# A change to a kernel

A Trainium2 kernel in raw Bass. Each change is traced through the code before it is run; then its result is given, and at the end why.

## The inputs

From the reference program:

~~~python
D_MODEL = 1024
BATCH = 1
SEQ = 256
DEPTH = 2
CHUNK = 64
HEAD_DIM = 64
N_Q_HEADS = 8
N_KV_HEADS = 2
ATTN_WIDTH = N_Q_HEADS * HEAD_DIM
KV_WIDTH = N_KV_HEADS * HEAD_DIM
WINDOW = 128
WINDOW_CHUNKS = WINDOW // CHUNK
ROPE_DIM = HEAD_DIM // 4
ROPE_THETA = 500000.0
CONV_WIDTH = D_MODEL // 2
CONV_KERNEL = 31
SSM_WIDTH = D_MODEL // 2
SSM_GROUP = 16
SSM_GROUPS = SSM_WIDTH // SSM_GROUP
SSM_STATE = 64
N_BRANCH = 3
D_FF = -(-8 * D_MODEL // (3 * 256)) * 256
EPS = 1e-6
DT_MIN = 1e-3
DT_MAX = 1e-1
NEG_INF = -1e30
OFF_K = ATTN_WIDTH
OFF_V = OFF_K + KV_WIDTH
OFF_CA = OFF_V + KV_WIDTH
OFF_CB = OFF_CA + CONV_WIDTH
OFF_SU = OFF_CB + CONV_WIDTH
OFF_G = OFF_SU + SSM_WIDTH
IN_WIDTH = OFF_G + N_BRANCH * D_MODEL
kernel_name = "hybrid_swa_conformer_s5_adaln_trunk"
~~~

The reference program's inputs, by name, type and shape:

~~~text
x: float32 [1, 256, 1024]
c: float32 [1, 1024]
positions: int32 [1, 256]
w_mod: float32 [2, 1024, 6144]
b_mod: float32 [2, 6144]
norm1_g: float32 [2, 1024]
w_in: float32 [2, 1024, 5376]
attn_sinks: float32 [2, 8]
w_attn_o: float32 [2, 512, 1024]
conv_dw_w: float32 [2, 31, 512]
conv_dw_b: float32 [2, 512]
conv_ln_g: float32 [2, 512]
conv_ln_b: float32 [2, 512]
conv_pw_w: float32 [2, 512, 1024]
ssm_a_re: float32 [2, 32, 64]
ssm_a_im: float32 [2, 32, 64]
ssm_log_dt: float32 [2, 32]
ssm_b_re: float32 [2, 32, 64, 16]
ssm_b_im: float32 [2, 32, 64, 16]
ssm_c_re: float32 [2, 32, 16, 64]
ssm_c_im: float32 [2, 32, 16, 64]
ssm_d: float32 [2, 512]
ssm_glu_a: float32 [2, 512, 1024]
ssm_glu_b: float32 [2, 512, 1024]
w_out: float32 [2, 1024, 1024]
norm2_g: float32 [2, 1024]
w_ffn_in: float32 [2, 1024, 5632]
w_ffn_out: float32 [2, 2816, 1024]
final_norm_g: float32 [1024]
~~~

## The kernel

This version passes the check below. Parts that the changes do not touch are left out, as marked.

~~~python
from contextlib import ExitStack
import numpy as np
import concourse.bass as bass
from concourse import mybir
ALU = mybir.AluOpType
ACT = mybir.ActivationFunctionType
F32 = mybir.dt.float32
F32R = mybir.dt.float32r
I32 = mybir.dt.int32
AX_X = mybir.AxisListType.X
P = 128
D = 1024
T = 256
DEPTH = 2
DK = D // P
HEAD = 64
NQ = 8
# ... lines 18 to 20 left out
TAPS = 31
PAD = TAPS - 1
CW = 512
CT = CW // P
ST = 16
GROUP = 16
# ... lines 27 to 39 left out
C2 = float(np.float32(np.round((TWO_PI - C1) * 2**22) / 2**22))
C3 = float(np.float32(TWO_PI - C1 - C2))
# ... lines 42 to 50 stand in the diff
        names += [("fg", n), ("fu", n)]
        if n:
            names += [("fo", n - 1)]
    return names + [("fo", FK // 2 - 1)]
NAMES = block_names()
NB = len(NAMES)
AT = {name: i for i, name in enumerate(NAMES)}
N_UNITS = {"ao": 2, "cp": 2, "gla": 2, "glb": 2}
UNIT0 = [sum(N_UNITS.get(NAMES[j][0], 1) for j in range(i)) for i in range(NB + 1)]
# ... lines 60 to 85 stand in the diff
def mod_ends_at(l, i):
    return [3 * m[0] + m[1] for m in mods_at(l, i) if m[2] == DK - 1] if i >= 0 else []
def used(mi):
    return (mi // NB) * UNITS + UNIT0[mi % NB + 1]
def plan_loads():
    items = [("mod", 0, 0, k) for k in range(DK)]
# ... lines 92 to 95 left out
    count, slot_of, landed, after = [0] * N_RAW, {}, {}, {}
    owner = [None] * N_RAW
    for n, item in enumerate(items):
# ... lines 99 to 119 left out
def trunk(nc, A, out):
    with ExitStack() as ctx:
        def sb(name, shape, dt=F32):
            return ctx.enter_context(nc.sbuf_tensor(name, shape, dt))
        def sem(name):
            return ctx.enter_context(nc.semaphore(name))
        bank = [ctx.enter_context(nc.psum_tensor(f"bank{n}", [P, 512], F32)) for n in range(8)]
        b_mod, b_y = bank[2], bank[3]
        b_bu = [bank[4], bank[5]]
        b_s, b_t = bank[6], bank[7]
# ... lines 130 to 142 left out
        prod = [sb(f"prod{n}", [P, 4, T]) for n in range(2)]
# ... lines 144 to 146 left out
        yc = sb("yc", [P, CT, T])
        qT = h[:, 0:4, :]
        kT = sb("kT", [P, T])
        vv = sb("vv", [P, 3, P])
        rtmp = m[:, 0:2, :]
        pr = h[:, 4:6, :].rearrange("p a b -> p (a b)").rearrange("p (t k) -> p t k", t=4)
        pT = h[:, 6:8, :].rearrange("p a b -> p (a b)").rearrange("p (t k) -> p t k", t=4)
        tmp = sb("tmp", [P, 2, T])
        rinv = sb("rinv", [P, T])
        vT = mean = rinv
        modrow = sb("modrow", [P, 512])
        cosr = sb("cosr", [P, T])
        sinr = sb("sinr", [P, T])
        iota = sb("iota", [P, T])
        ident = sb("ident", [P, P])
        ones = sb("ones", [P, P])
        rot = sb("rot", [P, P])
        consts = sb("consts", [P, 16])
        rows = prod[1][:, 0, 0:P]
        ldt = sb("ldt", [ST, 2])
        ldtr = prod[1][0:ST, 0, P:2 * P]
        taps = prod[0][0:TAPS, 0:2, :].rearrange("p a b -> p (a b)")
        vec = [sb(f"vec{l}", [P, P]) for l in range(DEPTH)]
        ldv = [sb(f"ldv{l}", [P, ST]) for l in range(DEPTH)]
        tapv = [sb(f"tapv{l}", [P, CT, TAPS]) for l in range(DEPTH)]
        sink = sb("sink", [P, DEPTH, NQ])
# ... lines 173 to 175 left out
        cact = sb("cact", [P, DK])
        cact32 = sb("cact32", [P, DK, 32])
        small = sb("small", [P, 24, ST])
        bn = yc[:, 0:2, :].rearrange("p a (s i) -> p a s i", i=GROUP)
        cn = yc[:, 2:4, :].rearrange("p a (s n) -> p a s n", n=HEAD)
# ... lines 181 to 192 left out
        posi = modrow[:, 0:T].bitcast(I32)
        s_const, s_const2, s_bc, s_x = sem("const_landed"), sem("late_const_landed"), sem("bc_landed"), sem("x_landed")
        s_rows = [sem(f"rows_landed{l}") for l in range(DEPTH)]
# ... lines 196 to 200 left out
        ldt_spread, vec_tr, vec_cp, x_tr, x_cp, silu_c, c_ready = (
            sem(n) for n in "ldt_spread vec_tr vec_cp x_tr x_cp silu_c c_ready".split())
        mod_row, mod_tr, mod_ready = (
            sem(n) for n in "mod_row mod_tr mod_ready".split())
# ... lines 205 to 209 left out
        qk_ready, rot_ready, rope_ready, vt_ready, v_ready = (
            sem(n) for n in "qk_ready rot_ready rope_ready vt_ready v_ready".split())
# ... lines 212 to 215 left out
        gate_ready, ao_read, cp_read, glsig_ready, gl_read, gl_done = (
            sem(n) for n in "gate_ready ao_read cp_read glsig_ready gl_read gl_done".split())
# ... lines 218 to 221 left out
        rope_ang, rope_sin, rope_tab, tab_ang, tab_sin, tab_ready = (
            sem(n) for n in "rope_ang rope_sin rope_tab tab_ang tab_sin tab_ready".split())
        fin_ready, fin_tr, fin_cp = (
            sem(n) for n in "fin_ready fin_tr fin_cp".split())
        w_in, w_ffn_in = A["w_in"], A["w_ffn_in"]
# ... lines 227 to 253 stand in the diff
                k4 = dst.rearrange("p (k n) -> p k n", k=4)
                if kind in ("su", "ca", "cb", "ga", "gc", "gs", "kv"):
# ... lines 256 to 266 left out
                if kind == "wo":
                    return [(k8, by_k(A["w_out"], l)[:, :, n * BC:(n + 1) * BC])]
                if kind in ("fg", "fu"):
# ... lines 270 to 287 stand in the diff
                    sp.wait_ge(s_lo[e], LO_NO[(was[1], was[2])] + 1)
                elif was:
                    sp.wait_ge(s_modused, MOD_NO[was] + 1)
                dst = raw[SLOT[item]][:, :]
                if item[0] == "mod":
                    _, l, ng, k = item
                    sp.dma_start(dst, A["w_mod"][l, k * P:(k + 1) * P, ng * MODC:(ng + 1) * MODC]).then_inc(s_land[SLOT[item]], 16)
                else:
                    for d, src in main(item[1], item[2], dst):
# ... lines 297 to 303 stand in the diff
            sp.wait_ge(s_out, 32)
        @block.tensor
        def _(pe):
            mm = nc.tensor.matmul
# ... lines 308 to 327 left out
            def mod_block(l, ng, k):
                item = ("mod", l, ng, k)
                pe.wait_ge(s_land[SLOT[item]], LANDED[item])
                if MOD_NO[item] == 0:
# ... lines 332 to 337 stand in the diff
                last.then_inc(s_modused, 1)
            def mod_columns(n):
# ... lines 340 to 343 left out
            def mean_square(n):
                if n == 0:
                    pe.wait_ge(s_const2, 16 * 5)
# ... lines 347 to 372 left out
            def ssm_out(l, pair):
# ... lines 374 to 379 left out
                for c, w in enumerate((0, 2, 2, 1)):
                    for t in (2 * pair, 2 * pair + 1):
                        r = 32 * (t % 4)
                        half = (t // 4) % 2
                        last = mm(b_y[r:r + 32, half * T:(half + 1) * T], cl[:, w, t // 4, r:r + 32], prod[t % 2][:, c, :],
# ... lines 385 to 403 stand in the diff
                j, g = divmod(r, 2)
                p = slice(g * HEAD, (g + 1) * HEAD)
                if r == 0:
                    pe.wait_ge(rope_ready, 3 * l + 3)
# ... lines 408 to 441 left out
            def conv_stat(l, n):
                if n == 0:
                    pe.wait_ge(at_lo, 4 * (l + 1))
                pe.wait_ge(conv_ready if n == 0 else csq_ready, l + 1)
                src = yc[:, :, :] if n == 0 else uc[:, :, 0:T]
                for c in range(CT):
                    last = mm(b_t[:, n * T:(n + 1) * T], ones[:, :], src[:, c, :], start=(c == 0), stop=(c == CT - 1), skip_group_check=True)
                last.then_inc(csum_ready if n == 0 else cvar_ready, 1)
            def bc_transposes(l, n):
# ... lines 451 to 458 left out
                for c in range(CT):
# ... lines 460 to 466 stand in the diff
                pe.wait_ge(s_lo[lo_engine(i)], LO_NO[(l, i)] + 1)
# ... lines 468 to 478 left out
                elif kind in ("ao", "cp", "gla", "glb"):
                    if n == 0 and kind != "gla":
                        pe.wait_ge({"ao": at_lo, "cp": c_lo, "glb": ys_lo}[kind], {"ao": 4 * (l + 1), "cp": l + 1, "glb": l + 1}[kind])
                    for half in range(2):
                        o = unit_bank(l, i, half)
                        for c in range(2):
                            cols = slice((2 * half + c) * P, (2 * half + c + 1) * P)
                            for k in range(4):
# ... lines 487 to 493 stand in the diff
                    if n == 0:
                        pe.wait_ge(cstd_ready, l + 1)
                    for c in range(DK):
# ... lines 497 to 500 left out
                                         n == 0 and k == 0 and c % 2 == 0, n == NF - 1 and k == 1)
# ... lines 502 to 508 stand in the diff
                    for c in range(2):
                        for k in range(DK):
# ... lines 511 to 572 stand in the diff
                for k in range(DK):
# ... lines 574 to 590 left out
        def _(act):
            step = Steps(s_act)
            fn = nc.scalar.activation
            def halves(ap):
                return ap.rearrange("p (c t) -> p c t", c=2)
# ... lines 596 to 622 left out
            def mix_hi(l, c):
                act.wait_ge(h_ready, H_PER_LAYER * l + H0["wo"] + c + 1)
                fn(hhi[:, 2 * c:2 * c + 2, :], h[:, 2 * c:2 * c + 2, :], ACT.Copy).then_inc(hhi_ready, 1)
            def mod_copy(n):
                act.wait_ge(s_modused, DK * (n + 1))
                if n:
                    act.wait_ge(mod_tr, n)
                fn(modrow[:, :], b_mod[:, :], ACT.Copy).then_inc(mod_row, 1)
            def prep(l):
                fn(small[:, 0, :], ldv[l][:, :], ACT.Exp).then_inc(prep_exp, 1)
                act.wait_ge(prep_ang, l + 1)
                fn(small[:, 3, :], small[:, 2, :], ACT.Exp).then_inc(prep_mag, 1)
                act.wait_ge(prep_arg, l + 1)
                fn(small[:, 6, :], small[:, 5, :], ACT.Sin)
                fn(small[:, 7, :], small[:, 5, :], ACT.Sin, scale=0.5).then_inc(prep_sin, 1)
            def bc_copy(l, n):
                act.wait_ge(bc_tr, 4 * l + n + 1)
                src = b_y[:, :].rearrange("p (c s) -> p c s", c=CT)
                if n < 2:
                    fn(bl[:, n], src, ACT.Copy).then_inc(bc_cp, 1)
# ... lines 643 to 647 left out
            def table(l, n):
                q = slice(4 * n, 4 * n + 4)
                act.wait_ge(tab_ang, 4 * l + n + 1)
                fn(stab[:, q, :], m[:, :, :], ACT.Sin, scale=2 * PI_LOW)
                fn(ctab[:, q, :], m[:, :, :], ACT.Sin, scale=PI_LOW).then_inc(tab_sin, 1)
            def softmax_exp(l, r):
                n = 4 * l + r
                act.wait_ge(mx_ready, n + 1)
                if n:
                    act.wait_ge(pt_ready, n)
                for t in range(4):
                    fn(pr[:, t, :], b_s[:, t * KEYS:(t + 1) * KEYS], ACT.Exp, bias=nmx[:, t:t + 1], scale=HEAD ** -0.5, accum_out=den[:, t:t + 1])
                fn(esink[:, :], esink[:, :], ACT.Exp).then_inc(ex_ready, 1)
            def probs_copy(l, r):
                act.wait_ge(pt_ready, 4 * l + r + 1)
                fn(pT[:, :, :], b_t[:, :].rearrange("p (t q) -> p t q", t=4), ACT.Copy).then_inc(pt_copied, 1)
            def att_hi(l, r):
                j, g = divmod(r, 2)
                p = slice(g * HEAD, (g + 1) * HEAD)
                act.wait_ge(pv_ready, 4 * l + r + 1)
                fn(bhi[p, :, j * P:(j + 1) * P], b_t[p, :].rearrange("p (t q) -> p t q", t=4), ACT.Copy).then_inc(at_hi, 1)
            def conv_mean(l):
                act.wait_ge(csum_ready, l + 1)
                fn(mean[:, :], b_t[:, 0:T], ACT.Copy, scale=1.0 / CW).then_inc(mean_ready, 1)
                act.wait_ge(cent_ready, l + 1)
                fn(uc[:, :, 0:T], yc[:, :, :], ACT.Square).then_inc(csq_ready, 1)
# ... lines 674 to 683 left out
            def ssm_hi(l):
                act.wait_ge(y_used, 2 * (l + 1))
                act.wait_ge(s_unit, used(l * NB + AT[("cp", 1)]))
                fn(bhi[:, :, :], ys[:, :, :], ACT.Copy).then_inc(ys_hi, 1)
            def post(l, i):
# ... lines 689 to 713 left out
                elif kind == "fg":
# ... lines 715 to 718 left out
                    fn(gate[:, a:a + 2, :], halves(b), ACT.Silu).then_inc(silu_ready, 1)
                elif kind == "fu":
                    act.wait_ge(act_ready, l * NF + n + 1)
                    if n >= 2:
# ... lines 723 to 771 stand in the diff
                    if NAMES[i][0] == "gla":
# ... lines 773 to 786 left out
        def _(dve):
            step = Steps(s_dve)
            V = nc.vector
            def then(ins):
                dve.wait_ge(s_dve, step(ins))
            def bcast(ap, n):
                return ap.rearrange("p (a o) -> p a o", o=1).to_broadcast([ap.shape[0], ap.shape[1], n])
            def rows4(ap, n):
                return ap.rearrange("p (o t) -> p o t", o=1).to_broadcast([P, n, T])
            def halves(ap):
                return ap.rearrange("p (c t) -> p c t", c=2)
# ... lines 798 to 808 left out
            def reduce_angle(dst, src, k):
                then(V.tensor_scalar(k, src, 1.0 / TWO_PI, ROUND, ALU.mult, ALU.add))
                then(V.tensor_scalar(k, k, ROUND, None, ALU.subtract))
                then(V.scalar_tensor_tensor(out=dst, in0=k, scalar=-C1, in1=src, op0=ALU.mult, op1=ALU.add))
                then(V.scalar_tensor_tensor(out=dst, in0=k, scalar=-C2, in1=dst, op0=ALU.mult, op1=ALU.add))
                then(V.scalar_tensor_tensor(out=dst, in0=k, scalar=-C3, in1=dst, op0=ALU.mult, op1=ALU.add))
                return V.tensor_scalar(dst, dst, PI_LOW, -PI_LOW, ALU.min, ALU.max)
# ... lines 816 to 846 left out
            def bc_source(l, n):
# ... lines 848 to 863 left out
                else:
# ... lines 865 to 867 left out
                    for g in range(2):
                        last = V.tensor_scalar(csrc[:, :, g * HEAD:(g + 1) * HEAD], cn[:, n - 2], consts[:, 4 + g:5 + g], None, ALU.mult)
                last.then_inc(bc_src, 1)
            def table(l, n):
                k = prod[0][:, :, :]
                if l or n:
                    dve.wait_ge(tab_sin, 4 * l + n)
                then(V.tensor_tensor(m[:, :, :], rows4(iota[:, :], 4), bcast(small[:, 9, 4 * n:4 * n + 4], T), ALU.mult))
                then(V.tensor_scalar(k, m[:, :, :], ROUND, None, ALU.add))
                then(V.tensor_scalar(k, k, ROUND, None, ALU.subtract))
                V.tensor_tensor(m[:, :, :], m[:, :, :], k, ALU.subtract).then_inc(tab_ang, 1)
            def table_cos(l, n):
                q = slice(4 * n, 4 * n + 4)
                dve.wait_ge(tab_sin, 4 * l + n + 1)
                then(V.tensor_tensor(ctab[:, q, :], ctab[:, q, :], ctab[:, q, :], ALU.mult))
                then(V.tensor_scalar(ctab[:, q, :], ctab[:, q, :], -2.0, 1.0, ALU.mult, ALU.add))
# ... lines 884 to 900 left out
            def norm(l, kind, n, s, shift):
                norm_root(n)
                h0 = H_PER_LAYER * l + H0[kind]
                for k in range(DK + 2):
# ... lines 905 to 907 left out
                    if k >= 2:
                        j = k - 2
                        dve.wait_ge(hhi_ready, h0 + j + 1)
                        V.scalar_tensor_tensor(out=hlo[:, j, :], in0=h[:, j, :], scalar=modv[:, shift + j:shift + j + 1], in1=hhi[:, j, :].bitcast(F32),
                                               op0=ALU.add, op1=ALU.subtract).then_inc(hlo_ready, 1)
            def mix_lo(l, c):
# ... lines 914 to 931 stand in the diff
                sk = sink[:, l, 4 * g:4 * g + 4]
                b = b_s[:, :].rearrange("p (t k) -> p t k", t=4)
# ... lines 934 to 940 left out
            def softmax_norm(l, r):
                dve.wait_ge(ex_ready, 4 * l + r + 1)
                then(V.tensor_tensor(den[:, :], den[:, :], esink[:, :], ALU.add))
                then(V.reciprocal(rden[:, :], den[:, :]))
                V.tensor_tensor(pr[:, :, :], pr[:, :, :], bcast(rden[:, :], KEYS), ALU.mult).then_inc(pr_ready, 1)
            def att_lo(l, r):
                j, g = divmod(r, 2)
                p = slice(g * HEAD, (g + 1) * HEAD)
                dve.wait_ge(at_hi, 4 * l + r + 1)
                V.tensor_tensor(blo[p, :, j * P:(j + 1) * P], b_t[p, :].rearrange("p (t q) -> p t q", t=4),
                                bhi[p, :, j * P:(j + 1) * P].bitcast(F32), ALU.subtract).then_inc(at_lo, 1)
# ... lines 952 to 972 left out
            def ssm_y(l, half):
                n = 2 * l + half
                dve.wait_ge(y_ready, 8 * (n + 1))
                for c in range(2):
                    k = 2 * half + c
                    last = V.scalar_tensor_tensor(out=ys[:, k, :], in0=u_ssm[:, k, :], scalar=vec[l][:, R_D + k:R_D + k + 1],
# ... lines 979 to 985 stand in the diff
                            last = V.tensor_scalar(yc[:, c, :], uc[:, c, 0:T], w, vec[l][:, R_DWB + c:R_DWB + c + 1], ALU.mult, ALU.add)
                        else:
                            dve.wait_ge(s_dve, step.n - 1)
# ... lines 989 to 993 left out
            def conv_center(l):
                dve.wait_ge(mean_ready, l + 1)
                V.tensor_tensor(yc[:, :, :], yc[:, :, :], rows4(mean[:, :], 4), ALU.subtract).then_inc(cent_ready, 1)
            def conv_norm(l):
                dve.wait_ge(cstd_ready, l + 1)
                then(V.reciprocal(mean[:, :], mean[:, :]))
                V.tensor_tensor(yc[:, :, :], yc[:, :, :], rows4(mean[:, :], 4), ALU.mult).then_inc(cnorm_ready, 1)
                dve.wait_ge(c_hi, l + 1)
                V.tensor_tensor(blo[:, :, :], yc[:, :, :], bhi[:, :, :].bitcast(F32), ALU.subtract).then_inc(c_lo, 1)
            def ssm_lo(l):
                dve.wait_ge(ys_hi, l + 1)
                V.tensor_tensor(blo[:, :, :], ys[:, :, :], bhi[:, :, :].bitcast(F32), ALU.subtract).then_inc(ys_lo, 1)
            def post(l, i):
# ... lines 1007 to 1049 left out
                elif kind == "fo" and n == NF - 1:
                    for k in range(DK):
                        if k % 2 == 0:
                            if k < DK - 2:
                                dve.wait_ge(ffn_sum, 3 * l + k // 2 + 1)
                            else:
                                dve.wait_ge(s_unit, used(l * NB + i))
                        last = V.scalar_tensor_tensor(out=x[:, k, :], in0=bank[4 + k // 2][:, (k % 2) * T:(k % 2 + 1) * T],
# ... lines 1058 to 1115 stand in the diff
                        if i in BC_AT:
# ... lines 1117 to 1123 stand in the diff
                    post(l, i)
                    if NAMES[i] == ("wo", 3):
                        norm(l, "fg", 2 * l + 1, scale2, M_SH2)
                if l + 1 < DEPTH:
                    norm(l + 1, "su", 2 * l + 2, scale1, M_SH1)
# ... lines 1129 to 1145 left out
    rot = np.zeros((P, P), np.float32)
# ... lines 1147 to 1150 left out
    iota = np.broadcast_to(np.arange(T, dtype=np.float32), (P, T))
# ... lines 1152 to 1158 left out
    A = {n: nc.dram_tensor(f"in_{n}", a.shape, mybir.dt.from_np(a.dtype), kind="ExternalInput").ap() for n, a in arrays.items()}
# ... lines 1160 to 1163 left out
~~~

## The check

Each version is built for the chip and then run in the instruction-level simulator with its race detector on. The run must end, and the outputs must be finite and agree with the reference within bounds. A version can fail by a data race, a semaphore race, a deadlock, NaN or inf, wrong values, a read of memory that it has not written, or a refusal by the build. The simulator fills memory that was never written with NaN and refuses most reads of bytes that still belong to an earlier tile.

## Change 1, to the kernel above

~~~diff
--- before.py
+++ after.py
@@ -42,9 +42,9 @@
 R_BMOD, R_N1, R_N2, R_DWB, R_LNG, R_LNB, R_D, R_ARE, R_AIM, R_FIN, R_C = 0, 48, 56, 64, 68, 72, 76, 80, 96, 112, 120
 M_SH1, M_SC1, M_G1, M_SH2, M_SC2, M_G2 = 0, 8, 16, 24, 32, 40
 def block_names():
-    names = [("su", 0), ("su", 1), ("q", 0), ("q", 1), ("kv", 0), ("cb", 0), ("ca", 0), ("cb", 1), ("ca", 1)]
+    names = [("su", 0), ("q", 0), ("q", 1), ("kv", 0), ("cb", 0), ("ca", 0), ("cb", 1), ("ca", 1)]
     names += [("ga", n) for n in range(4)] + [("ao", 0), ("ao", 1)]
-    names += [("gc", n) for n in range(4)] + [("cp", 0), ("cp", 1)]
+    names += [("gc", 0), ("gc", 1), ("gc", 2), ("su", 1), ("gc", 3), ("cp", 0), ("cp", 1)]
     names += [("gs", n) for n in range(4)] + [("glb", 0), ("gla", 0), ("glb", 1), ("gla", 1)]
     names += [("wo", n) for n in range(4)]
     for n in range(FK // 2):
@@ -60,26 +60,32 @@
 BANK0 = [sum(N_UNITS.get(NAMES[j][0], 1) for j in range(i) if NAMES[j][0] != "fo") for i in range(NB + 1)]
 UNITS, BANKS = UNIT0[NB], BANK0[NB]
 NF = FK // 2
-SSM_PAIRS = [2, 4, 6, 8, 17, 19, 21, 23]
-SSM_IN_AT = {i: n for n, i in enumerate(SSM_PAIRS)}
-SSM_OUT_AT = {i + 2: n for n, i in enumerate(SSM_PAIRS)}
-SSM_AT = {i + c: 2 * n + c for n, i in enumerate(SSM_PAIRS) for c in range(2)}
 H_PER_LAYER, H0 = 2 * DK + 4, {"su": 0, "wo": DK, "fg": DK + 4}
-ROPE_AT = AT[("cb", 0)] + 1
-ATTN_AT = {7: 0, 8: 1, 9: 2, 10: 3}
-CONV_AT = {9 + n: (n // 4, n % 4) for n in range(8)}
-CONV_NORM_AT = 17
-MOD_AT = {5 + n: (1, n) for n in range(DK)} | {14 + n: (2, n) for n in range(DK)}
-NEXT_MOD_AT = {AT[("fg", 1)] + 3 * n: (0, n) for n in range(DK)}
+SSM_PAIRS = [2, 6, 10, 14, 36, 39, 42, 45]
+SSM_IN_AT = {t: n for n, t in enumerate(SSM_PAIRS)}
+SSM_OUT_AT = {t + 4: n for n, t in enumerate(SSM_PAIRS)}
+SSM_AT = {t + 2 * c: 2 * n + c for n, t in enumerate(SSM_PAIRS) for c in range(2)}
+SSM_Y_AT = {SSM_PAIRS[4 * n + 3] + 4: n for n in range(2)}
+SSM_SPLIT_AT = SSM_PAIRS[7] + 4
+ROPE_Q_AT, ROPE_K_AT = 8, 9
+SCORES_AT = {11 + 3 * r: r for r in range(4)}
+PROBS_AT = {t + 2: r for t, r in SCORES_AT.items()}
+ATTEND_AT = {t + 3: r for t, r in SCORES_AT.items()}
+CONV_AT = {18 + n: divmod(n, 8) for n in range(16)}
+CONV_MEAN_AT, CONV_VAR_AT = 34, 36
+MOD_AT = {5 + n: (1, n) for n in range(DK)} | {15 + n: (2, n) for n in range(DK)}
 PREP_AT = AT[("fg", 1)]
-BC_AT = {PREP_AT + 1 + 2 * n: n for n in range(4)}
-TABLE_AT = {AT[("fg", 5 + n)]: n for n in range(4)}
-FIRST_TABLE_AT = {0: 2, 1: 3}
+NEXT_MOD_AT = {PREP_AT + 3 * n: (0, n) for n in range(DK)}
+BC_AT = {PREP_AT + 1 + 3 * n: n for n in range(4)}
+BC_TR_AT = {i + 2: n for i, n in BC_AT.items()}
+TABLE_AT = {PREP_AT + 13 + 4 * n: n for n in range(4)}
+FIRST_TABLE_AT = {2: 1, 5: 2, 8: 3}
 N_LOADS = {"q": 4, "ao": 2}
 N_RAW, N_HI, N_LO = 4, 3, 2
 AHEAD = 2
+LO_POOL = (3, 26)
 def lo_engine(i):
-    return "pool" if NAMES[i][0] not in ("wo", "fg", "fu", "fo") else "dve"
+    return "pool" if LO_POOL[0] <= i < LO_POOL[1] else "dve"
 def mods_at(l, i):
     found = [(l, *MOD_AT[i])] if i in MOD_AT else []
     return found + ([(l + 1, *NEXT_MOD_AT[i])] if i in NEXT_MOD_AT and l + 1 < DEPTH else [])
@@ -227,27 +233,36 @@
         def by_k(w, l):
             return w[l].rearrange("(k p) n -> p k n", p=P)
         block = ctx.enter_context(nc.Block())
+        def small_vectors(eng, l):
+            if l:
+                eng.wait_ge(vec_tr, 1)
+            for r0, n, name in ((R_BMOD, 48, "b_mod"), (R_N1, 8, "norm1_g"), (R_N2, 8, "norm2_g"), (R_DWB, 4, "conv_dw_b"),
+                                (R_LNG, 4, "conv_ln_g"), (R_LNB, 4, "conv_ln_b"), (R_D, 4, "ssm_d")):
+                eng.dma_start(rows[r0:r0 + n, :], A[name][l].rearrange("(r c) -> r c", c=P)).then_inc(s_rows[l], 16)
+            for r0, name in ((R_ARE, "ssm_a_re"), (R_AIM, "ssm_a_im")):
+                eng.dma_start(rows[r0:r0 + ST, :], A[name][l].rearrange("(s g) n -> s (g n)", g=2)).then_inc(s_rows[l], 16)
+            eng.dma_start(rows[R_FIN:R_FIN + DK, :], A["final_norm_g"].rearrange("(r c) -> r c", c=P)).then_inc(s_rows[l], 16)
+            eng.dma_start(rows[R_C:R_C + DK, :], A["c"].rearrange("b (r c) -> (b r) c", c=P)).then_inc(s_rows[l], 16)
+            eng.dma_start(ldt[:, :], A["ssm_log_dt"][l].rearrange("(s g) -> s g", g=2)).then_inc(s_rows[l], 16)
+            eng.dma_start(taps, A["conv_dw_w"][l]).then_inc(s_rows[l], 16)
+        def b_and_c(eng, l):
+            for c, name in enumerate(("ssm_b_re", "ssm_b_im")):
+                eng.dma_start(bn[:, c], A[name][l].rearrange("g n i -> (g n) i").rearrange("(s p) i -> p s i", p=P)).then_inc(s_bc, 16)
+            for c, name in enumerate(("ssm_c_re", "ssm_c_im")):
+                eng.dma_start(cn[:, c], A[name][l].rearrange("g o n -> (g o) n").rearrange("(s p) n -> p s n", p=P)).then_inc(s_bc, 16)
+        def load_x(eng):
+            for j in range(2):
+                eng.dma_start(h[:, 4 * j:4 * j + 4, :].rearrange("p a b -> p (a b)"), A["x"][0, j * P:(j + 1) * P, :]).then_inc(s_x, 16)
+        def late_constants(eng):
+            eng.dma_start(ones[:, :], A["c_ones"]).then_inc(s_const2, 16)
+            eng.dma_start(rot[:, :], A["c_rot"]).then_inc(s_const2, 16)
+            eng.dma_start(iota[:, :], A["c_iota"]).then_inc(s_const2, 16)
+            eng.dma_start(posi, A["positions"].to_broadcast([P, T])).then_inc(s_const2, 16)
+            eng.dma_start(sink[:, :, :], A["attn_sinks"].rearrange("(o l) q -> o l q", o=1).to_broadcast([P, DEPTH, NQ])).then_inc(s_const2, 16)
         @block.sync
         def _(sp):
             sp.dma_start(ident[:, :], A["c_ident"]).then_inc(s_const, 16)
             sp.dma_start(consts[:, :], A["c_small"]).then_inc(s_const, 16)
-            def small_vectors(l):
-                if l:
-                    sp.wait_ge(vec_tr, 1)
-                for r0, n, name in ((R_BMOD, 48, "b_mod"), (R_N1, 8, "norm1_g"), (R_N2, 8, "norm2_g"), (R_DWB, 4, "conv_dw_b"),
-                                    (R_LNG, 4, "conv_ln_g"), (R_LNB, 4, "conv_ln_b"), (R_D, 4, "ssm_d")):
-                    sp.dma_start(rows[r0:r0 + n, :], A[name][l].rearrange("(r c) -> r c", c=P)).then_inc(s_rows[l], 16)
-                for r0, name in ((R_ARE, "ssm_a_re"), (R_AIM, "ssm_a_im")):
-                    sp.dma_start(rows[r0:r0 + ST, :], A[name][l].rearrange("(s g) n -> s (g n)", g=2)).then_inc(s_rows[l], 16)
-                sp.dma_start(rows[R_FIN:R_FIN + DK, :], A["final_norm_g"].rearrange("(r c) -> r c", c=P)).then_inc(s_rows[l], 16)
-                sp.dma_start(rows[R_C:R_C + DK, :], A["c"].rearrange("b (r c) -> (b r) c", c=P)).then_inc(s_rows[l], 16)
-                sp.dma_start(ldt[:, :], A["ssm_log_dt"][l].rearrange("(s g) -> s g", g=2)).then_inc(s_rows[l], 16)
-                sp.dma_start(taps, A["conv_dw_w"][l]).then_inc(s_rows[l], 16)
-            def b_and_c(l):
-                for c, name in enumerate(("ssm_b_re", "ssm_b_im")):
-                    sp.dma_start(bn[:, c], A[name][l].rearrange("g n i -> (g n) i").rearrange("(s p) i -> p s i", p=P)).then_inc(s_bc, 16)
-                for c, name in enumerate(("ssm_c_re", "ssm_c_im")):
-                    sp.dma_start(cn[:, c], A[name][l].rearrange("g o n -> (g o) n").rearrange("(s p) n -> p s n", p=P)).then_inc(s_bc, 16)
             def main(l, i, dst):
                 kind, n = NAMES[i]
                 k8 = dst.rearrange("p (k n) -> p k n", k=DK)
@@ -270,18 +285,9 @@
                     c0 = n * BC + (DFF if kind == "fu" else 0)
                     return [(k8, by_k(w_ffn_in, l)[:, :, c0:c0 + BC])]
                 return [(dst.rearrange("p (k n) -> p k n", k=2), by_k(A["w_ffn_out"], l)[:, 2 * n:2 * n + 2, :])]
-            small_vectors(0)
             for n, item in enumerate(ITEMS):
-                if n == 2:
-                    for j in range(2):
-                        sp.dma_start(h[:, 4 * j:4 * j + 4, :].rearrange("p a b -> p (a b)"), A["x"][0, j * P:(j + 1) * P, :]).then_inc(s_x, 16)
-                    b_and_c(0)
-                    sp.dma_start(ones[:, :], A["c_ones"]).then_inc(s_const2, 16)
-                    sp.dma_start(rot[:, :], A["c_rot"]).then_inc(s_const2, 16)
-                    sp.dma_start(iota[:, :], A["c_iota"]).then_inc(s_const2, 16)
-                    sp.dma_start(posi, A["positions"].to_broadcast([P, T])).then_inc(s_const2, 16)
-                    sp.dma_start(sink[:, :, :], A["attn_sinks"].rearrange("(o l) q -> o l q", o=1).to_broadcast([P, DEPTH, NQ])).then_inc(s_const2, 16)
-                    small_vectors(1)
+                if n == DK + 2:
+                    small_vectors(sp, 1)
                 was = AFTER[item]
                 if was and was[0] == "main":
                     e = lo_engine(was[2])
@@ -297,7 +303,7 @@
                         sp.dma_start(d, src).then_inc(s_land[SLOT[item]], 16)
                     if item[1] == 0 and DEPTH > 1 and item[2] == AT[("wo", 0)]:
                         sp.wait_ge(bc_src, 4)
-                        b_and_c(1)
+                        b_and_c(sp, 1)
             for j in range(2):
                 sp.wait_ge(fin_cp, 2 * j + 2)
                 sp.dma_start(out[0, j * P:(j + 1) * P, :], h[:, 4 * j:4 * j + 4, :].rearrange("p a b -> p (a b)")).then_inc(s_out, 16)
@@ -332,6 +338,8 @@
                     pe.wait_ge(c_ready, 1)
                 elif k == 0:
                     pe.wait_ge(mod_ready, MOD_NO[item] // DK)
+                    if ng == 1:
+                        pe.wait_ge(v_ready, l + 1)
                 for q in range(4):
                     last = mm(b_mod[32 * q:32 * q + 32, :], cact32[:, k, :], raw[SLOT[item]][:, q * 512:(q + 1) * 512],
                               start=(k == 0), stop=(k == DK - 1), skip_group_check=True)
@@ -385,19 +393,18 @@
                                   start=(c == 0), stop=(c == 3), skip_group_check=True)
                         if c == 3:
                             last.then_inc(y_ready, 1)
-            def rotate(l):
-                pe.wait_ge(qk_ready, 3 * l + 3)
-                for c in range(3):
-                    o = (b_s, b_t, b_s)[c]
-                    if c == 2:
-                        pe.wait_ge(rope_ready, 3 * l + 1)
-                    for j in range(2 if c < 2 else 1):
-                        src = qT[:, 2 * c + j, :] if c < 2 else kT[:, :]
-                        last = mm(o[:, j * T:(j + 1) * T], rot[:, :], src, start=(j == 0), stop=True, skip_group_check=True)
-                    last.then_inc(rot_ready, 1)
-                pe.wait_ge(rope_ready, 3 * l + 2)
+            def rotate(l, c):
+                pe.wait_ge(qk_ready, 3 * l + c + 1)
+                if c == 2:
+                    pe.wait_ge(rope_ready, 3 * l + 1)
+                o = (b_s, b_t, b_s)[c]
+                for j in range(2 if c < 2 else 1):
+                    src = qT[:, 2 * c + j, :] if c < 2 else kT[:, :]
+                    last = mm(o[:, j * T:(j + 1) * T], rot[:, :], src, start=(j == 0), stop=True, skip_group_check=True)
+                last.then_inc(rot_ready, 1)
+            def v_transposes(l):
                 for c, t0 in enumerate((0, CHUNK, P)):
-                    last = nc.tensor.transpose(b_t[:, c * P:(c + 1) * P], vT[:, t0:t0 + P], ident[:, :])
+                    last = nc.tensor.transpose(b_mod[:, c * P:(c + 1) * P], vT[:, t0:t0 + P], ident[:, :])
                 last.then_inc(vt_ready, 1)
             def scores(l, r):
                 n = 4 * l + r
@@ -460,7 +467,7 @@
                     src = bsrc[:, 4 * c:4 * c + 4, :].rearrange("p a b -> p (a b)") if n < 2 else csrc[:, c, :]
                     last = nc.tensor.transpose(b_y[:, c * P:(c + 1) * P], src, ident[:, :])
                 last.then_inc(bc_tr, 1)
-            def main_block(l, i, mid):
+            def main_block(l, i, middle):
                 kind, n = NAMES[i]
                 mi = l * NB + i
                 W, V = whi[mi % N_HI], wlo[mi % N_LO]
@@ -487,7 +494,7 @@
                                 last = hi_lo(o[:, c * T:(c + 1) * T], w4[0][:, k, cols], w4[1][:, k, cols], bhi[:, k, :], blo[:, k, :], k == 0, k == 3)
                         last.then_inc(s_unit, 1)
                         if half == 0:
-                            mid()
+                            middle()
                 elif kind == "fo":
                     w2 = [w[:, :].rearrange("p (k n) -> p k n", k=2) for w in (W, V)]
                     pe.wait_ge(act_lo, l * NF + n + 1)
@@ -502,7 +509,7 @@
                         if n == NF - 1 and c % 2 and c < DK - 1:
                             last.then_inc(ffn_sum, 1)
                         if c == 3:
-                            mid()
+                            middle()
                     last.then_inc(s_unit, 1)
                 else:
                     o = unit_bank(l, i)
@@ -511,62 +518,67 @@
                             st = [w[:, k, c * P:(c + 1) * P] for w in w8]
                             last = hi_lo(o[:, c * T:(c + 1) * T], st[0], st[1], hhi[:, k, :], hlo[:, k, :], k == 0, k == DK - 1)
                         if c == 0:
-                            mid()
+                            middle()
                     last.then_inc(s_unit, 1)
-            pe.wait_ge(s_const, 32)
-            for l in range(DEPTH):
+            def small_columns(l):
                 pe.wait_ge(s_rows[l], 16 * N_ROWS)
                 pe.wait_ge(ldt_spread, l + 1)
-                if l:
-                    pe.wait_ge(vec_cp, l)
-                nc.tensor.transpose(b_mod[:, 0:P], rows, ident[:, :])
-                nc.tensor.transpose(b_mod[:, P:P + ST], ldtr, ident[0:ST, 0:ST])
+                nc.tensor.transpose(b_t[:, 0:P], rows, ident[:, :])
+                nc.tensor.transpose(b_t[:, P:P + ST], ldtr, ident[0:ST, 0:ST])
                 for c in range(CT):
-                    last = nc.tensor.transpose(b_mod[:, 256 + c * 32:256 + c * 32 + TAPS], taps[:, c * P:(c + 1) * P], ident[0:TAPS, 0:TAPS])
+                    last = nc.tensor.transpose(b_t[:, 256 + c * 32:256 + c * 32 + TAPS], taps[:, c * P:(c + 1) * P], ident[0:TAPS, 0:TAPS])
                 last.then_inc(vec_tr, 1)
-                if l == 0:
-                    pe.wait_ge(s_x, 32)
-                    for k in range(DK):
-                        for j in range(2):
-                            last = nc.tensor.transpose(bank[4 + k // 2][:, (k % 2) * T + j * P:(k % 2) * T + (j + 1) * P],
-                                                       h[:, 4 * j + k // 2, (k % 2) * P:(k % 2 + 1) * P], ident[:, :])
-                        if k % 2:
-                            last.then_inc(x_tr, 1)
-            pe.wait_ge(vec_cp, DEPTH)
+            def side(l, t):
+                if t == ROPE_Q_AT:
+                    rotate(l, 0)
+                    rotate(l, 1)
+                if t == ROPE_K_AT:
+                    rotate(l, 2)
+                    v_transposes(l)
+                if t in PROBS_AT:
+                    probs_t(l, PROBS_AT[t])
+                if t in ATTEND_AT:
+                    attend(l, ATTEND_AT[t])
+                if t in SCORES_AT:
+                    scores(l, SCORES_AT[t])
+                if t in SSM_OUT_AT:
+                    ssm_out(l, SSM_OUT_AT[t])
+                if t in SSM_IN_AT:
+                    ssm_in(l, SSM_IN_AT[t])
+                if t in (CONV_MEAN_AT, CONV_VAR_AT):
+                    conv_stat(l, int(t == CONV_VAR_AT))
+            pe.wait_ge(s_const, 32)
+            small_columns(0)
+            pe.wait_ge(s_x, 32)
+            pe.wait_ge(vec_cp, 1)
+            for k in range(DK):
+                for j in range(2):
+                    last = nc.tensor.transpose(bank[4 + k // 2][:, (k % 2) * T + j * P:(k % 2) * T + (j + 1) * P],
+                                               h[:, 4 * j + k // 2, (k % 2) * P:(k % 2 + 1) * P], ident[:, :])
+                if k % 2:
+                    last.then_inc(x_tr, 1)
             mean_square(0)
             for k in range(DK):
-                mod_block(0, 0, k)
                 if k >= 4:
                     bc_transposes(0, k - 4)
+                mod_block(0, 0, k)
             mod_columns(0)
             spread(0)
             for l in range(DEPTH):
                 for i in range(NB):
-                    for n in mod_ends_at(l, i - 1):
+                    for n in mod_ends_at(l, i - 2):
                         mod_columns(n)
                     for m3 in mods_at(l, i):
                         mod_block(*m3)
-                    if i == ROPE_AT:
-                        rotate(l)
-                    if i - 1 in ATTN_AT:
-                        probs_t(l, ATTN_AT[i - 1])
-                    if i in ATTN_AT:
-                        scores(l, ATTN_AT[i])
-                    if i in SSM_OUT_AT:
-                        ssm_out(l, SSM_OUT_AT[i])
-                    if i in SSM_IN_AT:
-                        ssm_in(l, SSM_IN_AT[i])
-                    if i in (CONV_NORM_AT, CONV_NORM_AT + 1):
-                        conv_stat(l, i - CONV_NORM_AT)
-                    if l + 1 < DEPTH and i - 1 in BC_AT:
-                        bc_transposes(l + 1, BC_AT[i - 1])
+                    side(l, 2 * i)
+                    if (l, i) == (0, 1):
+                        small_columns(1)
+                    if l + 1 < DEPTH and i in BC_TR_AT:
+                        bc_transposes(l + 1, BC_TR_AT[i])
                     if NAMES[i] == ("fg", 0):
                         mean_square(2 * l + 1)
                         spread(2 * l + 1)
-                    def mid():
-                        if i - 1 in ATTN_AT:
-                            attend(l, ATTN_AT[i - 1])
-                    main_block(l, i, mid)
+                    main_block(l, i, lambda: side(l, 2 * i + 1))
                 mean_square(2 * l + 2)
                 spread(2 * l + 2)
             for j in range(2):
@@ -723,49 +735,55 @@
                         act.wait_ge(s_unit, used(l * NB + AT[("fo", n - 2)]))
                     a = 2 * (n % 2)
                     fn(bhi[:, a:a + 2, :], gate[:, a:a + 2, :], ACT.Copy).then_inc(act_hi, 1)
+            def side(l, t):
+                if t in PROBS_AT:
+                    probs_copy(l, PROBS_AT[t])
+                if t in ATTEND_AT:
+                    att_hi(l, ATTEND_AT[t])
+                if t in SCORES_AT:
+                    softmax_exp(l, SCORES_AT[t])
+                if t == CONV_MEAN_AT:
+                    conv_mean(l)
+                if t == CONV_VAR_AT:
+                    conv_silu(l)
+                if t == SSM_SPLIT_AT:
+                    ssm_hi(l)
+            small_vectors(act, 0)
+            load_x(act)
+            b_and_c(act, 0)
+            late_constants(act)
             act.wait_ge(vec_cp, 1)
             fn(cact[:, :], vec[0][:, R_C:R_C + DK], ACT.Silu).then_inc(silu_c, 1)
+            prep(0)
             for n in range(4):
                 act.wait_ge(x_tr, n + 1)
                 fn(x[:, 2 * n:2 * n + 2, :], halves(bank[4 + n][:, :]), ACT.Copy).then_inc(x_cp, 1)
-            act.wait_ge(s_const2, 16 * 5)
             norm(0)
-            prep(0)
+            table(0, 0)
             for n in range(4):
                 bc_copy(0, n)
-            act.wait_ge(rope_ang, 1)
-            fn(sinr[:, :], tmp[:, 0, :], ACT.Sin)
-            fn(cosr[:, :], tmp[:, 0, :], ACT.Sin, scale=0.5).then_inc(rope_sin, 1)
-            for n in range(2):
-                table(0, n)
-            mod_copy(0)
             for mi in range(AHEAD):
                 hi(mi)
+            mod_copy(0)
             norm_hi(0, "su", M_SH1)
             for l in range(DEPTH):
                 for i in range(NB):
                     hi(l * NB + i + AHEAD)
                     for n in mod_ends_at(l, i):
                         mod_copy(n)
-                    if i - 1 in ATTN_AT:
-                        probs_copy(l, ATTN_AT[i - 1])
-                    if i in ATTN_AT:
-                        softmax_exp(l, ATTN_AT[i])
-                    if i - 1 in ATTN_AT:
-                        att_hi(l, ATTN_AT[i - 1])
-                    if i == CONV_NORM_AT:
-                        conv_mean(l)
-                    if i == CONV_NORM_AT + 1:
-                        conv_silu(l)
-                    if i == AT[("glb", 0)]:
-                        ssm_hi(l)
+                    side(l, 2 * i)
+                    side(l, 2 * i + 1)
                     if l + 1 < DEPTH:
                         if i == PREP_AT:
                             prep(l + 1)
-                        if i - 1 in BC_AT:
-                            bc_copy(l + 1, BC_AT[i - 1])
+                        if i in BC_TR_AT:
+                            bc_copy(l + 1, BC_TR_AT[i])
                         if i in TABLE_AT:
                             table(l + 1, TABLE_AT[i])
+                    if (l, i) == (0, 1):
+                        act.wait_ge(rope_ang, 1)
+                        fn(sinr[:, :], tmp[:, 0, :], ACT.Sin)
+                        fn(cosr[:, :], tmp[:, 0, :], ACT.Sin, scale=0.5).then_inc(rope_sin, 1)
                     if l == 0 and i in FIRST_TABLE_AT:
                         table(0, FIRST_TABLE_AT[i])
                     post(l, i)
@@ -914,18 +932,18 @@
                 dve.wait_ge(hhi_ready, H_PER_LAYER * l + H0["wo"] + c + 1)
                 q = slice(2 * c, 2 * c + 2)
                 V.tensor_tensor(hlo[:, q, :], h[:, q, :], hhi[:, q, :].bitcast(F32), ALU.subtract).then_inc(hlo_ready, 1)
-            def rope(l):
-                for c in range(3):
-                    dve.wait_ge(rot_ready, 3 * l + c + 1)
-                    w = 2 if c < 2 else 1
-                    src = halves((b_s, b_t, b_s)[c][:, :])[:, 0:w, :]
-                    q = qT[:, 2 * c:2 * c + 2, :] if c < 2 else kT[:, :].rearrange("p (o t) -> p o t", o=1)
-                    step(V.tensor_tensor(rtmp[:, 0:w, :], src, rows4(sinr[:, :], w), ALU.mult))
-                    then(V.tensor_tensor(q, q, rows4(cosr[:, :], w), ALU.mult))
-                    V.tensor_tensor(q, q, rtmp[:, 0:w, :], ALU.add).then_inc(rope_ready, 1)
-                    dve.wait_ge(rope_ready, 3 * l + c + 1)
+            def rope(l, c):
+                dve.wait_ge(rot_ready, 3 * l + c + 1)
+                w = 2 if c < 2 else 1
+                src = halves((b_s, b_t, b_s)[c][:, :])[:, 0:w, :]
+                q = qT[:, 2 * c:2 * c + 2, :] if c < 2 else kT[:, :].rearrange("p (o t) -> p o t", o=1)
+                step(V.tensor_tensor(rtmp[:, 0:w, :], src, rows4(sinr[:, :], w), ALU.mult))
+                then(V.tensor_tensor(q, q, rows4(cosr[:, :], w), ALU.mult))
+                V.tensor_tensor(q, q, rtmp[:, 0:w, :], ALU.add).then_inc(rope_ready, 1)
+                dve.wait_ge(rope_ready, 3 * l + c + 1)
+            def v_copy(l):
                 dve.wait_ge(vt_ready, l + 1)
-                V.tensor_copy(vv[:, :, :], b_t[:, 0:3 * P].rearrange("p (c d) -> p c d", c=3)).then_inc(v_ready, 1)
+                V.tensor_copy(vv[:, :, :], b_mod[:, 0:3 * P].rearrange("p (c d) -> p c d", c=3)).then_inc(v_ready, 1)
             def softmax_max(l, r):
                 n = 4 * l + r
                 j, g = divmod(r, 2)
@@ -979,7 +997,7 @@
                                                   in1=b_y[:, c * T:(c + 1) * T], op0=ALU.mult, op1=ALU.add)
                 last.then_inc(y_used, 1)
             def conv(l, pair, seg):
-                for k in range(8 * seg, min(8 * seg + 8, TAPS)):
+                for k in range(4 * seg, min(4 * seg + 4, TAPS)):
                     for c in (2 * pair, 2 * pair + 1):
                         w = tapv[l][:, c, k:k + 1]
                         if k == 0:
@@ -1058,58 +1076,66 @@
                                                       scalar=modv[:, M_G2 + k:M_G2 + k + 1], in1=x[:, k, :], op0=ALU.mult, op1=ALU.add)
                         if k % 2:
                             last.then_inc(x_next, 1)
-            for l in range(DEPTH):
+            def small_vectors_in(l):
                 dve.wait_ge(s_rows[l], 16 * N_ROWS)
                 V.tensor_copy(ldtr.rearrange("s (g n) -> s g n", g=2), bcast(ldt[:, :], HEAD)).then_inc(ldt_spread, 1)
                 dve.wait_ge(vec_tr, l + 1)
-                V.tensor_copy(vec[l][:, :], b_mod[:, 0:P])
-                V.tensor_copy(ldv[l][:, :], b_mod[:, P:P + ST])
-                V.tensor_copy(tapv[l][:, :, :], b_mod[:, 256:384].rearrange("p (c k) -> p c k", c=CT)[:, :, 0:TAPS]).then_inc(vec_cp, 1)
-                if l == 0:
-                    dve.wait_ge(silu_c, 1)
-                    V.tensor_copy(cact32[:, :, :], bcast(cact[:, :], 32)).then_inc(c_ready, 1)
+                V.tensor_copy(vec[l][:, :], b_t[:, 0:P])
+                V.tensor_copy(ldv[l][:, :], b_t[:, P:P + ST])
+                V.tensor_copy(tapv[l][:, :, :], b_t[:, 256:384].rearrange("p (c k) -> p c k", c=CT)[:, :, 0:TAPS]).then_inc(vec_cp, 1)
+            def side(l, t):
+                if t == ROPE_Q_AT:
+                    rope(l, 0)
+                    rope(l, 1)
+                if t == ROPE_K_AT:
+                    rope(l, 2)
+                    v_copy(l)
+                if t - 1 in SCORES_AT:
+                    softmax_norm(l, SCORES_AT[t - 1])
+                if t in ATTEND_AT:
+                    att_lo(l, ATTEND_AT[t])
+                if t in SCORES_AT:
+                    softmax_max(l, SCORES_AT[t])
+                if t in SSM_Y_AT:
+                    ssm_y(l, SSM_Y_AT[t])
+                if t == SSM_SPLIT_AT:
+                    ssm_lo(l)
+                if t == CONV_MEAN_AT:
+                    conv_center(l)
+                if t in SSM_AT:
+                    ssm(l, SSM_AT[t])
+                if t in CONV_AT:
+                    conv(l, *CONV_AT[t])
+                if t == CONV_VAR_AT:
+                    conv_norm(l)
+            small_vectors_in(0)
+            dve.wait_ge(silu_c, 1)
+            V.tensor_copy(cact32[:, :, :], bcast(cact[:, :], 32)).then_inc(c_ready, 1)
             prep(0)
+            dve.wait_ge(s_const2, 16 * 5)
+            then(V.tensor_copy(tmp[:, 1, :], posi))
+            table(0, 0)
+            table_cos(0, 0)
             for n in range(4):
                 bc_source(0, n)
-            dve.wait_ge(s_const2, 16 * 5)
-            then(V.tensor_copy(tmp[:, 1, :], posi))
-            then(V.tensor_scalar(tmp[:, 1, :], tmp[:, 1, :], consts[:, 6:7], None, ALU.mult))
-            reduce_angle(tmp[:, 0, :], tmp[:, 1, :], rtmp[:, 0, :]).then_inc(rope_ang, 1)
-            dve.wait_ge(rope_sin, 1)
-            then(V.tensor_tensor(cosr[:, :], cosr[:, :], cosr[:, :], ALU.mult))
-            then(V.tensor_scalar(cosr[:, :], cosr[:, :], -2.0, 1.0, ALU.mult, ALU.add))
-            for n in range(2):
-                table(0, n)
-                table_cos(0, n)
             mod_vectors(0, 0)
             norm(0, "su", 0, scale1, M_SH1)
             for l in range(DEPTH):
                 for i in range(NB):
                     lo(l * NB + i + AHEAD)
-                    for n in mod_ends_at(l, i - 1):
+                    for n in mod_ends_at(l, i - 2):
                         mod_vectors(*divmod(n, 3))
-                    if i == AT[("cb", 0)]:
+                    if i == 1:
                         then(V.memset(uc[:, :, 0:PAD], 0.0))
-                    if i == ROPE_AT:
-                        rope(l)
-                    if i in ATTN_AT:
-                        softmax_max(l, ATTN_AT[i])
-                    if i in SSM_OUT_AT and SSM_OUT_AT[i] % 4 == 3:
-                        ssm_y(l, SSM_OUT_AT[i] // 4)
-                    if i - 1 in ATTN_AT:
-                        att_lo(l, ATTN_AT[i - 1])
-                    if i in SSM_AT:
-                        ssm(l, SSM_AT[i])
-                    if i in ATTN_AT:
-                        softmax_norm(l, ATTN_AT[i])
-                    if i in CONV_AT:
-                        conv(l, *CONV_AT[i])
-                    if i == CONV_NORM_AT:
-                        conv_center(l)
-                    if i == CONV_NORM_AT + 1:
-                        conv_norm(l)
-                    if i == AT[("glb", 0)]:
-                        ssm_lo(l)
+                    side(l, 2 * i)
+                    side(l, 2 * i + 1)
+                    if (l, i) == (0, 1):
+                        small_vectors_in(1)
+                        then(V.tensor_scalar(tmp[:, 1, :], tmp[:, 1, :], consts[:, 6:7], None, ALU.mult))
+                        reduce_angle(tmp[:, 0, :], tmp[:, 1, :], rtmp[:, 0, :]).then_inc(rope_ang, 1)
+                        dve.wait_ge(rope_sin, 1)
+                        then(V.tensor_tensor(cosr[:, :], cosr[:, :], cosr[:, :], ALU.mult))
+                        then(V.tensor_scalar(cosr[:, :], cosr[:, :], -2.0, 1.0, ALU.mult, ALU.add))
                     if l + 1 < DEPTH:
                         if i == PREP_AT:
                             prep(l + 1)
@@ -1117,7 +1143,8 @@
                             bc_source(l + 1, BC_AT[i])
                         if i in TABLE_AT:
                             table(l + 1, TABLE_AT[i])
-                            table_cos(l + 1, TABLE_AT[i])
+                        if i - 1 in TABLE_AT:
+                            table_cos(l + 1, TABLE_AT[i - 1])
                     if l == 0 and i in FIRST_TABLE_AT:
                         table(0, FIRST_TABLE_AT[i])
                         table_cos(0, FIRST_TABLE_AT[i])
~~~

### Trace

1. The hunks, in order.
   - Constants: `("su", 1)` moves to block 17. The side schedule is now keyed by half-blocks t = 2i and 2i+1. The tables SSM, ROPE, SCORES, CONV, MOD, BC, TABLE and FIRST_TABLE are rewritten, and `lo_engine` is now a range.
   - Loads: `small_vectors`, `b_and_c`, x and the late constants become helpers. Layer 0 is issued from ACT. `small_vectors(sp, 1)` is issued by SP before item DK+2 = 10.
   - PE: adds a `v_ready` wait before mod group 1, splits `rotate`, moves V transposes to `b_mod`, moves the small columns to `b_t`, adds `side(l, t)`, and runs `small_columns(1)` in block 1 of layer 0.
   - ACT and DVE: get matching `side` functions. The rope table and the layer-1 small vectors move to (0, 1). `rope` is split, and conv segments now hold 4 taps.

2. Block numbers: su0 0, q0 1, q1 2, kv 3, cb0 4, ca0 5, cb1 6, ca1 7, ga 8-11, ao 12-13, gc0-gc2 14-16, su1 17, gc3 18, cp 19-20, gs 21-24, glb0 25, gla0 26, glb1 27, gla1 28, wo 29-32, fg0 33. `ROPE_Q_AT` = 8 is block 4, after q0, q1 and kv, so `qk_ready` 3l+1 to 3l+3 come from blocks already issued. SSM pair 4 enters at t = 36 (block 18), after su1 in block 17. The orders of production hold.

3. Attention: scores are at t = 11, 14, 17, 20 and attend at 14, 17, 20, 23. The last is in block 11, and ao needs `at_lo` 4(l+1) in block 12. At t = 14 all engines handle round 0's finish before round 1's start. Closed by that order.

4. V transposes in `b_mod`: could mod group 1 overwrite them before the DVE copy? Group (1, 0) starts at block 5, while `v_transposes` is at t = 9 (block 4). The new `pe.wait_ge(v_ready, l + 1)` holds the matmul until `V.tensor_copy(vv...)` has completed. Closed for that direction.

5. Conv: 16 segments at t = 18 to 33. Seg 7 covers taps 28 to 30, so all 31 taps are covered for each pair. `conv_center` comes at t = 34 and `conv_norm` at 36. cp needs `c_lo` in block 19. Counts agree.

6. Deadlock at (0, 1): DVE waits for `s_rows[1]`, filled by SP before item 10. SP has by then issued item 9. The eight mod items are consumed before the loop, so nothing in block 1 blocks SP. PE `small_columns(1)` waits for `ldt_spread` 2, which DVE gives after `side(0, 2)`, whose `ssm_in` PE has already issued. ACT waits for `rope_ang`, which DVE gives after `vec_tr` 2. No cycle appears.

7. Aliases of the staging buffers: `taps = prod[0][0:TAPS, 0:2, :]`, `rows = prod[1][:, 0, 0:P]`, and `ldtr` is also in prod[1]. DVE `table` has `k = prod[0][:, :, :]`. `ssm_out` reads `prod[t % 2][:, c, :]` for states 2·pair and 2·pair+1, so state 0 lives in prod[0] and state 1 in prod[1]. The body of `ssm` is left out; the printed schedule runs it on DVE for one state per entry, and those products must be in place before `ssm_out`.

8. Does `table(0, 0)` collide with the layer-1 taps DMA? With four raw slots, items 8 and 9 wait for earlier mod blocks. Mod block k = 4 follows `bc_transposes(0, 0)`, which needs a `bc_source` issued after `table_cos(0, 0)`. That orders the table before item 10, as far as the printed lines show.

9. Does state 0 of the SSM collide with the same DMA? `SSM_AT` is {2: 0, 4: 1, 6: 2, 8: 3, ...}. At block 1 DVE runs `side(0, 2)`, which is `ssm(0, 0)` into prod[0]. Only afterwards does it call `small_vectors_in(1)`, with `dve.wait_ge(s_rows[1], ...)`. SP issues the taps DMA after `eng.wait_ge(vec_tr, 1)` alone, plus its item waits. Nothing printed makes the DMA's write of prod[0][0:31, 0:2] wait for the DVE products. The old code finished both layers' small vectors before the block loop, and that protection is gone. The products can come last and overwrite the taps that `small_columns(1)` transposes.

10. The PE side of the same place: `small_columns(1)` is issued in block 1, reading `taps` from prod[0], while `ssm_out(0, 0)` is at t = 6 (block 3) and reads prod[0] as state 0. One buffer has to hold both contents over overlapping lifetimes, so a mere delay does not save it.

11. Tables against prod[0]: `FIRST_TABLE_AT = {2: 1, 5: 2, 8: 3}`. DVE block 2 runs `ssm(0, 1)` at t = 4 and then `table(0, 1)`, whose second operation writes `k` = prod[0]. PE reads state 0 from prod[0] in `ssm_out(0, 0)` at t = 6, block 3. The only wait on another engine in `table` is `tab_sin` 4l+n = 1, which ACT gave in the prologue. No wait covers the PE read. Previously tables 2 and 3 ran at blocks 0 and 1, before `ssm` began at block 2.

12. A middle trip: `table(0, 2)` at block 5 follows t = 10, where `ssm(0, 4)` uses prod[0] for pair 2. Its `ssm_out` is at t = 14, block 7. The same unguarded overwrite occurs. For layer 1 the tables run in the fg/fu/fo blocks after the last `ssm_out` at t = 49, and are clear.

13. Remaining places: `ssm_hi` at t = 49 precedes glb0 at block 25. `rtmp` aliases m, but `table_cos` waits for `tab_sin` before later DVE use of m. These close.

14. Weighing: the prod[0] conflicts in steps 9 and 11 occur in the first blocks of layer 0. They are accesses by DMA, DVE and PE to the same bytes, and between step 11's table write and PE's read there is no semaphore. Wrong values would follow too, but the race detector should meet the unordered pair first. The reserve is the omitted `ssm` body. The forecast is a data race on prod[0].

Verdict before the run: it fails with a data race (chance of passing: 7 in 100).

### Result

The version deadlocked.

~~~text
DeadlockException: Deadlock detected!
simulate(): machine quiescent with 8 timeline(s) still parked — deadlock:
  Core 0: PE waits for DVE, DVE waits for PE.
  Core 0: PE is stuck at I-573 (EventSemaphore, just before kernel.py:315): lo_ready_dve (Sem114) is 0 and must be >= 1. DVE I-9339 (TensorTensor, kernel.py:822) would add 1, but DVE is stuck at it; 83 more instructions would add to it.
  Core 0: DVE is stuck at I-9339 (TensorTensor, kernel.py:822): unit_ready (Sem111) is 0 and must be >= 1. PE I-628 (Matmult, kernel.py:317) would add 1, but comes 48 instructions after I-573, where PE is stuck; 147 more instructions would add to it.
  Core 0: PL is stuck at I-8048 (EventSemaphore, just before kernel.py:600): hi_ready (Sem110) is 3 and must be >= 4. ACT I-8277 (Activation, kernel.py:615) would add 1, but comes 2 instructions after I-8274, where ACT is stuck; 128 more instructions would add to it.
  Core 0: SP is stuck at I-95 (DMACopy, kernel.py:303): lo_ready_dve (Sem114) is 0 and must be >= 1. DVE I-9339 (TensorTensor, kernel.py:822) would add 1, but DVE is stuck at it; 83 more instructions would add to it.
  Core 0: ACT is stuck at I-8274 (Activation, kernel.py:704): unit_ready (Sem111) is 0 and must be >= 1. PE I-628 (Matmult, kernel.py:317) would add 1, but comes 48 instructions after I-573, where PE is stuck; 147 more instructions would add to it.
~~~

## Trying a fix

PE waits at its first main block for `lo_ready_dve` 1, still 0. DVE, at its TensorTensor, waits for `unit_ready` 1, which PE gives 48 instructions later. `LO_POOL = (3, 26)` moved blocks 0 to 2 to DVE, but DVE's first call is `lo(l * NB + i + AHEAD)`, index 2; it likely reuses block 0's `wlo`. Nobody splits blocks 0 and 1. They need a producer: Pool split both before the change, whereas the left-out DVE `lo` formerly met only blocks from wo0 on, so a DVE prologue call is less certain. Block 2 stays on DVE. Steps 9 to 11's prod[0] conflicts lie behind this stop: layer 1's vectors must be consumed before `ssm(0, 0)`, and tables 1 to 3 need other scratch; `yc` is free between `bc_source` and conv.

~~~diff
--- before.py
+++ after.py
@@ -86,5 +86,5 @@
 LO_POOL = (3, 26)
 def lo_engine(i):
-    return "pool" if LO_POOL[0] <= i < LO_POOL[1] else "dve"
+    return "pool" if i < AHEAD or LO_POOL[0] <= i < LO_POOL[1] else "dve"
 def mods_at(l, i):
     found = [(l, *MOD_AT[i])] if i in MOD_AT else []
@@ -571,7 +571,7 @@
                     for m3 in mods_at(l, i):
                         mod_block(*m3)
-                    side(l, 2 * i)
                     if (l, i) == (0, 1):
                         small_columns(1)
+                    side(l, 2 * i)
                     if l + 1 < DEPTH and i in BC_TR_AT:
                         bc_transposes(l + 1, BC_TR_AT[i])
@@ -888,5 +888,5 @@
                 last.then_inc(bc_src, 1)
             def table(l, n):
-                k = prod[0][:, :, :]
+                k = (yc if l == 0 and n else prod[0])[:, :, :]
                 if l or n:
                     dve.wait_ge(tab_sin, 4 * l + n)
@@ -1128,8 +1128,9 @@
                     if i == 1:
                         then(V.memset(uc[:, :, 0:PAD], 0.0))
+                    if (l, i) == (0, 1):
+                        small_vectors_in(1)
                     side(l, 2 * i)
                     side(l, 2 * i + 1)
                     if (l, i) == (0, 1):
-                        small_vectors_in(1)
                         then(V.tensor_scalar(tmp[:, 1, :], tmp[:, 1, :], consts[:, 6:7], None, ALU.mult))
                         reduce_angle(tmp[:, 0, :], tmp[:, 1, :], rtmp[:, 0, :]).then_inc(rope_ang, 1)
~~~

Pool again supplies the first two low halves, so PE finishes block 0 and `lo(2)` gets its unit. In block 1 PE transposes layer 1's staging and DVE copies it before any SSM product is written; `small_columns(1)` needs only layer 1's row loads, block 0's main work and DVE's spread, so no cycle returns. Tables 1 to 3 no longer touch prod[0]. The risk is a left-out alias of `tmp`, `m`, `bsrc` or prod, or another race that the deadlock hid. Chance of passing: 50 in 100.

The patched version passed the check.

The run confirms that the deadlock is cured; no chip ran the patched version. It hides nothing, but blocks 0 and 1 return from DVE to Pool in layer 1 too, where DVE's loop already reached them. No run tested the prod[0] hunks alone, so those races stay unproven. "Tables 1 to 3 no longer touch prod[0]" holds for layer 0; layer 1's still do. The choice of Pool rested on left-out lines; the run bears out that Pool splits blocks 0 and 1.

## Why change 1 failed

The deciding rule comes from the message and the code: a wait never passes when every increment that could satisfy it depends on an instruction behind that wait. Before the change Pool split the first `AHEAD` blocks, and the first DVE block was ("wo", 0), which DVE's loop reached. The Trainium skill's page "Debugging Trainium Hangs" names unsatisfiable waits as a cause of hangs, so a chip would hang too.

The trace in hindsight. Step 1 wrote "`lo_engine` is now a range", and no later step visited it. Step 6 looked for a cycle only at (0, 1) and closed with "No cycle appears", assuming that block 0 runs. Listing the DVE calls of `lo` would have shown that the first index is 2.

Step 14 ranked the conflicts on prod[0] first, and that ranking was false: the missing split comes earlier and holds on every schedule. The conflicts themselves were not reached, since PE stopped in block 0. Step 11's reasoning on `table(0, 1)`, which writes prod[0] while `ssm_out(0, 0)` is still due, is likely a real fault, though the body of `ssm` and the first lines of `ssm_out` are left out. The patched version has neither conflict: layer 0's later tables use `yc`, and `small_vectors_in(1)` comes before `side(l, 2 * i)`.

To carry over. When a change moves blocks to another engine in a kernel that prepares weights `AHEAD` blocks early, check that the prologue or loop of the engine whose semaphore the consumer waits on covers every moved block, the first `AHEAD` included, for instance by comparing the first index that the new engine's calls produce with the first index that the consumer waits for.
